# A change to a kernel

A Trainium2 kernel in raw Bass. Each change is traced through the code before it is run; then its result is given, and at the end why.

## The inputs

From the reference program:

~~~python
D_MODEL = 2048
BATCH = 1
SEQ = 512
DEPTH = 2
N_A_LAYERS = DEPTH // 2
N_B_LAYERS = DEPTH - N_A_LAYERS
EPS = 1e-6
ROPE_THETA = 500000.0
Q_BLOCK = 128
NEG = -1e30
MLA_HEADS = 16
MLA_Q_LORA = 512
MLA_KV_LORA = 512
MLA_NOPE = 128
MLA_ROPE = 64
MLA_QK = MLA_NOPE + MLA_ROPE
MLA_V = 128
MLA_WIDTH = MLA_HEADS * MLA_V
MLA_IN = MLA_Q_LORA + MLA_KV_LORA + MLA_ROPE + MLA_WIDTH
SWA_HEADS = 32
SWA_KV_HEADS = 8
SWA_GROUP = SWA_HEADS // SWA_KV_HEADS
SWA_HEAD_DIM = 64
SWA_ROPE = SWA_HEAD_DIM // 4
SWA_WINDOW = 128
SWA_WIDTH = SWA_HEADS * SWA_HEAD_DIM
SWA_KV_WIDTH = SWA_KV_HEADS * SWA_HEAD_DIM
SWA_IN = 2 * SWA_WIDTH
kernel_name = 'yoco_mla_swa_sink_hybrid'
_drawn_inputs = setup_inputs
def setup_inputs(seed: int = 0) -> dict:
    key = jax.random.key(seed)
    ks = jax.random.split(key, 24)
    f32 = jnp.float32
    def w(k, shape, fan_in):
        return jax.random.normal(k, shape, f32) * (fan_in ** -0.5)
    def gain(k, shape):
        return 1.0 + 0.02 * jax.random.normal(k, shape, f32)
    nA, nB = N_A_LAYERS, N_B_LAYERS
    x = jax.random.normal(ks[0], (BATCH, SEQ, D_MODEL), f32)
    offsets = jax.random.randint(ks[1], (BATCH, 1), 0, 4096, dtype=jnp.int32)
    positions = offsets + jnp.arange(SEQ, dtype=jnp.int32)[None, :]
    return {
        'x': x,
        'positions': positions,
        'a_norm': gain(ks[2], (nA, D_MODEL)),
        'a_w_in': w(ks[3], (nA, D_MODEL, MLA_IN), D_MODEL),
        'a_q_latent_norm': gain(ks[4], (nA, MLA_Q_LORA)),
        'a_w_q_up': w(ks[5], (nA, MLA_Q_LORA, MLA_HEADS * MLA_QK), MLA_Q_LORA),
        'a_kv_latent_norm': gain(ks[6], (nA, MLA_KV_LORA)),
        'a_w_kv_up': w(ks[7], (nA, MLA_KV_LORA, MLA_HEADS * (MLA_NOPE + MLA_V)), MLA_KV_LORA),
        'a_q_head_norm': gain(ks[8], (nA, MLA_QK)),
        'a_k_head_norm': gain(ks[9], (nA, MLA_QK)),
        'a_w_o': w(ks[10], (nA, MLA_WIDTH, D_MODEL), MLA_WIDTH),
        'kv_norm': gain(ks[11], (D_MODEL,)),
        'kv_w': w(ks[12], (D_MODEL, 2 * SWA_KV_WIDTH), D_MODEL),
        'kv_k_head_norm': gain(ks[13], (SWA_HEAD_DIM,)),
        'b_norm': gain(ks[14], (nB, D_MODEL)),
        'b_w_in': w(ks[15], (nB, D_MODEL, SWA_IN), D_MODEL),
        'b_q_head_norm': gain(ks[16], (nB, SWA_HEAD_DIM)),
        'b_sinks': 0.5 * jax.random.normal(ks[17], (nB, SWA_HEADS), f32),
        'b_w_o': w(ks[18], (nB, SWA_WIDTH, D_MODEL), SWA_WIDTH),
    }
def setup_inputs(seed=0):
    import zlib
    import numpy as np
    out = dict(_drawn_inputs(seed))
    spreads = {}
    factors = {'a_norm': 8.0,
     'a_q_latent_norm': 8.0,
     'a_kv_latent_norm': 8.0,
     'a_q_head_norm': 8.0,
     'a_k_head_norm': 8.0,
     'kv_norm': 8.0,
     'kv_k_head_norm': 8.0,
     'b_norm': 8.0,
     'b_q_head_norm': 8.0,
     'b_sinks': 196.972}
    for name, (base, spread) in spreads.items():
        noise = np.random.default_rng([zlib.crc32(name.encode()), seed]).standard_normal(out[name].shape)
        drawn = base * np.exp(spread * noise) if base else spread * noise
        out[name] = __import__('jax').numpy.asarray(drawn.astype(out[name].dtype))
    for name, factor in factors.items():
        out[name] = (out[name] * factor).astype(out[name].dtype)
    return out
~~~

## The kernel

This version passes the check below. Parts that the changes do not touch are left out, as marked.

~~~python
from contextlib import ExitStack
import concourse.bass as bass
from concourse import mybir
import numpy as np
ALU = mybir.AluOpType
ACT = mybir.ActivationFunctionType
F32 = mybir.dt.float32
F32R = mybir.dt.float32r
BF16 = mybir.dt.bfloat16
I32 = mybir.dt.int32
AX_X = mybir.AxisListType.X
P = 128
S = 512
TT = S // P
D = 2048
KD = D // P
# ... lines 17 to 19 left out
TWO_PI = 2.0 * np.pi
A_HEADS = 16
LORA = 512
KL = LORA // P
NOPE = 128
ROPE = 64
QK = NOPE + ROPE
VD = 128
KVW = NOPE + VD
A_SCALE = QK ** -0.5
A_GATE0 = 2 * LORA + ROPE
B_HEADS = 32
B_KV = 8
B_GRP = B_HEADS // B_KV
HD = 64
# ... lines 35 to 63 left out
PT_OFF = [0, 512, 896, 1152]
PT_W = [S - P * t for t in range(TT)]
# ... lines 66 to 69 left out
def two_pi_parts():
    parts, rest = [], TWO_PI
    for _ in range(3):
# ... lines 73 to 86 left out
def trunk(nc, x, positions, a_norm, a_w_in, a_q_latent_norm, a_w_q_up, a_kv_latent_norm, a_w_kv_up,
          a_q_head_norm, a_k_head_norm, a_w_o, kv_norm, kv_w, kv_k_head_norm, b_norm, b_w_in,
          b_q_head_norm, b_sinks, b_w_o, og_a_dram, og_b_dram, out):
    with ExitStack() as ctx:
        base = (nc.sbuf_base + 31) // 32 * 32
        ctx.enter_context(nc.sbuf_tensor("arena", [P, ARENA // 4], F32))
        def place(offset, *buffers):
            made = []
            for name, shape, dt in buffers:
                width = int(np.prod(shape[1:])) * (2 if dt == BF16 else 4)
                made.append(nc.alloc_sbuf_tensor_at(name, shape, dt, offset=base + offset))
                offset += (width + 31) // 32 * 32
            assert offset <= ARENA - 64, (buffers[-1][0], offset)
            return *made, offset
        (x_hi, x_lo, w_hi, w_lo, raw, ident, ident_bf, mask, ones, gcol, g_qn, g_kn, g_bk, g_bq, sink,
         rope_cc, rope_ss, r_bc, rx, rx2, latm, lat, ssx, ms, ss8, m8, r8, nmx, den, esk, rden, sk4,
         em, exps, sq_acc, sqt, junk, free) = place(
            0, ("x_hi", [P, KD, S], F32R), ("x_lo", [P, KD, S], F32R), ("w_hi", [P, RING, BW], F32R),
            ("w_lo", [P, RING, BW], F32R), ("raw", [P, NRAW, UW], F32), ("ident", [P, P], F32),
            ("ident_bf", [P, P], BF16), ("mask", [P, 2 * P], BF16), ("ones", [P, P], F32),
            ("gcol", [P, 56], F32), ("g_qn", [P, QK], F32), ("g_kn", [P, QK], F32), ("g_bk", [P, HD], F32),
            ("g_bq", [P, HD], F32), ("sink", [P, 2, B_HEADS], F32), ("rope_cc", [P, TT, ROPE], F32),
            ("rope_ss", [P, TT, ROPE], F32), ("r_bc", [P, S], F32), ("rx", [P, TT], F32),
            ("rx2", [P, TT], F32), ("latm", [P, 8], F32), ("lat", [P, 8], F32), ("ssx", [P, TT], F32),
            ("ms", [P, 8], F32), ("ss8", [P, 32], F32), ("m8", [P, 32], F32), ("r8", [P, 32], F32),
            ("nmx", [P, 16], F32), ("den", [P, 16], F32), ("esk", [P, 16], F32), ("rden", [P, 16], F32),
# ... lines 113 to 144 stand in the diff
        ft_ps = [bank("ft_ps0"), bank("ft_ps1")]
        gate_ps, o_ps = bank("gate_ps"), bank("o_ps")
        s_ps = [bank("s_ps0"), bank("s_ps1")]
        t_ps = [bank("t_ps0"), bank("t_ps1")]
        pv_ps = [o_ps, gate_ps]
        def sem(name):
            return ctx.enter_context(nc.semaphore(name))
        ld = [sem(f"ld{n}") for n in range(NRAW)]
        ld_x = [sem(f"ld_x{t}") for t in range(TT)]
        s_small, s_small2, s_chain_p, s_chain_d = sem("s_small"), sem("s_small2"), sem("s_chain_p"), sem("s_chain_d")
        s_scaled, s_hi, s_lo, s_ft = sem("s_scaled"), sem("s_hi"), sem("s_lo"), sem("s_ft")
        s_const, s_rows, s_rows_t, s_gcol = sem("s_const"), sem("s_rows"), sem("s_rows_t"), sem("s_gcol")
        s_red, s_sin, s_tab = sem("s_red"), sem("s_sin"), sem("s_tab")
        s_xt, s_xhi, s_xlo, s_ssx, s_rx = sem("s_xt"), sem("s_xhi"), sem("s_xlo"), sem("s_ssx"), sem("s_rx")
        s_csq, s_chi, s_clo, s_cacc = sem("s_csq"), sem("s_chi"), sem("s_clo"), sem("s_cacc")
        s_krrow, s_krt, s_kr, s_krrot, s_em = sem("s_krrow"), sem("s_krt"), sem("s_kr"), sem("s_krrot"), sem("s_em")
        s_statp, s_latm, s_lat = sem("s_statp"), sem("s_latm"), sem("s_lat")
        s_diag, s_rbp, s_rbc = sem("s_diag"), sem("s_rbp"), sem("s_rbc")
        s_score, s_max, s_exp, s_rden, s_pn = sem("s_score"), sem("s_max"), sem("s_exp"), sem("s_rden"), sem("s_pn")
        s_up, s_upev, s_m8, s_r8, s_norm = sem("s_up"), sem("s_upev"), sem("s_m8"), sem("s_r8"), sem("s_norm")
        s_krope, s_qprod, s_qrope, s_vcur = sem("s_krope"), sem("s_qprod"), sem("s_qrope"), sem("s_vcur")
        s_pt, s_pt_a, s_pt_d = sem("s_pt"), sem("s_pt_a"), sem("s_pt_d")
        s_qk, s_qk_a, s_qk_d = sem("s_qk"), sem("s_qk_a"), sem("s_qk_d")
        s_pv, s_gate, s_tanh, s_silu, s_og, s_ogst = (sem("s_pv"), sem("s_gate"), sem("s_tanh"), sem("s_silu"),
                                                      sem("s_og"), sem("s_ogst"))
        s_res, s_x1, s_x1sq, s_x1hi, s_x1lo, s_acc = (sem("s_res"), sem("s_x1"), sem("s_x1sq"), sem("s_x1hi"),
                                                      sem("s_x1lo"), sem("s_acc"))
        s_r1 = sem("s_r1")
        s_ftt, s_ftr, s_fev = sem("s_ftt"), sem("s_ftr"), sem("s_fev")
        s_ksq, s_kred, s_km, s_kpow, s_kn, s_kprod, s_kro = (sem("s_ksq"), sem("s_kred"), sem("s_km"), sem("s_kpow"),
                                                             sem("s_kn"), sem("s_kprod"), sem("s_kro"))
# ... lines 176 to 182 stand in the diff
        s_ptb, s_ptb_a, s_ptb_d, s_pvb = sem("s_ptb"), sem("s_ptb_a"), sem("s_ptb_d"), sem("s_pvb")
        s_gb, s_tb, s_lb, s_ogb, s_ogbst = sem("s_gb"), sem("s_tb"), sem("s_lb"), sem("s_ogb"), sem("s_ogbst")
        s_yr, s_y, s_ytr, s_yev = sem("s_yr"), sem("s_y"), sem("s_ytr"), sem("s_yev")
        s_st = [sem("s_st0"), sem("s_st1")]
        def blk(t, w):
            return t.rearrange("p (r w) -> p r w", w=w)
# ... lines 189 to 194 left out
        def _(sp):
            def load(c, more, per, dst_w, src):
# ... lines 197 to 200 left out
                sp.dma_start(blk(raw[:, c % NRAW, 0:n], dst_w), src).then_inc(ld[c % NRAW], 16)
# ... lines 202 to 241 left out
            for n in range(10):
                w, col = (w_in_b, n - 4) if n in (4, 5) else (w_kv, n if n < 4 else n - 2)
# ... lines 244 to 246 left out
            def body_b(g, last):
                for r in range(2):
                    load_tile(2 * (B_B + 2 + r) + OGU - 8, g, 2, w_in_b, (2 * g - 2 + r) * P + B_GATE0)
                for r in range(2):
                    col = (2 * g + r) * P + B_GATE0 if last else (2 * g + 2 + r) * P
# ... lines 252 to 283 left out
        def _(pool):
# ... lines 285 to 289 left out
            def scale(c, more, per, col, w, skip=0):
# ... lines 291 to 331 left out
            for r in range(2):
                ins = nc.gpsimd.tensor_tensor(latm[:, 4 * r:4 * r + 4], latm[:, 4 * r:4 * r + 4], rx2[:, :], ALU.mult)
# ... lines 334 to 336 left out
            for r in range(2):
                ins = nc.gpsimd.tensor_tensor(lat[:, 4 * r:4 * r + 4], latm[:, 4 * r:4 * r + 4], rx[:, :], ALU.mult)
            ins.then_inc(s_lat, 1)
            def rope_a(src, dst, prod_sem, prod, out_sem):
# ... lines 341 to 346 left out
                nc.gpsimd.tensor_tensor(dst, a_p1[:, :, :], a_p2[:, :, :], ALU.add).then_inc(out_sem, 1)
            pool.wait_ge(s_kr, 1)
            pool.wait_ge(s_tab, 1)
            link(nc.gpsimd.tensor_tensor(kr_g[:, :, :], kr[:, :, :],
                                         g_kn[:, NOPE:QK].unsqueeze(1).to_broadcast([P, TT, ROPE]), ALU.mult))
            chain[0] += 1
            rope_a(kr_g[:, :, :], kr_rot[:, :, :], s_chain_p, chain[0], s_krrot)
            pool.wait_ge(s_krrot, 1)
            def norm_a(i):
# ... lines 356 to 362 stand in the diff
                rope_a(a_tok[:, :, NOPE:QK], a_tok[:, :, NOPE:QK], s_qprod, i + 1, s_qrope)
            def p_norm(h, t):
                pool.wait_ge(s_rden, 4 * h + t + 1)
                w = P * (t + 1)
                v = prob[:, P_OFF[t]:P_OFF[t] + w]
# ... lines 368 to 370 left out
            scale(2 * B_G0, 0, 1, 0, P)
            nc.gpsimd.tensor_copy(v_cur[:, :, :], a_tok[:, :, 2 * QK:2 * QK + VD]).then_inc(s_vcur, 1)
# ... lines 373 to 424 left out
            def norm_b(g, tiles):
# ... lines 426 to 428 left out
                for r in range(2):
                    ins = nc.gpsimd.tensor_copy(k_dup[:, :, r * HD:(r + 1) * HD], kvb[:, :, bass.ds(g * HD, HD)])
# ... lines 431 to 470 left out
        def _(act):
            def copy(dst, src):
                return nc.scalar.activation(dst, src, ACT.Copy)
# ... lines 474 to 508 left out
            nc.scalar.activation(rope_cc[:, :, 0:ROPE // 2], red_c[:, :, :], ACT.Sin).then_inc(s_sin, 1)
            def latent(l, j, r):
# ... lines 511 to 514 left out
                copy(c_hi[:, n, :], ft_ps[r][:, :]).then_inc(s_chi, 1)
            for l in range(2):
                for j in range(4):
# ... lines 518 to 521 left out
                    elif n == 9:
                        hi(2 * B_UP0, 0, 1, 1, KL * QK, 0, s_ft, ft_done(7))
                        hi(2 * B_UP0 + 1, 0, 1, 1, UW, 0, s_ft, ft_done(7))
            def up_out(i, t):
# ... lines 526 to 543 stand in the diff
                nc.scalar.activation(prob[:, P_OFF[t]:P_OFF[t] + w], s_ps[t % 2][:, 0:w], ACT.Exp,
                                     bias=nmx[:, t:t + 1], accum_out=den[:, t:t + 1]).then_inc(s_exp, 1)
            def pt_out(h):
                for kt in (0, 2):
                    act.wait_ge(s_pt, 4 * h + kt + 1)
                    copy(prob_t[:, PT_OFF[kt]:PT_OFF[kt] + PT_W[kt]], t_ps[0][:, 0:PT_W[kt]]).then_inc(s_pt_a, 1)
            def tanh_a(h):
                act.wait_ge(s_gate, h + 1)
                nc.scalar.activation(silu[:, :], gate[:, :], ACT.Tanh, scale=0.5).then_inc(s_tanh, 1)
            act.wait_ge(s_lat, 1)
            for t in range(TT):
# ... lines 555 to 562 stand in the diff
                up_out(i, 0)
                exps_a(h, 0)
# ... lines 565 to 571 left out
                up_out(i, 3)
                if not last:
# ... lines 574 to 582 stand in the diff
            h = A_HEADS - 1
            exps_a(h, 0)
            hi(2 * B_GL, 0, 1, 0, UW, 0, s_up, 4 * A_HEADS)
            exps_a(h, 1)
            hi(2 * B_GL + 1, 0, 1, 0, UW, 0, s_up, 4 * A_HEADS)
# ... lines 588 to 590 left out
            def hi_og(u0, j0, j1):
                for j in range(j0, j1):
                    c = og_unit(u0, j)
                    act.wait_ge(ld[c % NRAW], loads(c))
                    copy(og_hi[:, 2 * j:2 * j + 2, :], blk(raw[:, c % NRAW, :], S)).then_inc(s_hi, 1)
# ... lines 596 to 601 left out
            def x1_out(j, r):
# ... lines 603 to 605 left out
                copy(x_hi[:, j, :], sqt[:, r, :]).then_inc(s_x1hi, 1)
            act.wait_ge(s_acc, 1)
            for r in range(2):
                act.wait_ge(s_x1, r + 1)
                nc.scalar.activation((silu if r else gate)[:, :], sqt[:, r, :], ACT.Square).then_inc(s_x1sq, 1)
                copy(x_hi[:, r, :], sqt[:, r, :]).then_inc(s_x1hi, 1)
# ... lines 612 to 619 left out
            def ft_out(n, f, r, first=False):
                act.wait_ge(s_ft, ft_done(f))
                if not first:
                    act.wait_ge(s_ftr, n - 1)
# ... lines 624 to 633 stand in the diff
                    hi_tile(2 * (B_KQV + n + 2) + OGU, 0, 1, 1 - n % 2, UNSCALED, F_KQV + 3 + n)
                if n == 8:
                    kt_out(0)
                    qt_out(0)
            def exps_b(c, hh):
                act.wait_ge(s_nmb, c + 1)
                for n in range(TT):
                    if n == 0:
                        src, dst = s_ps[0][:, 0:P], probb[:, 0, P:2 * P]
                    else:
                        src = (s_ps[0][:, P:3 * P], s_ps[1][:, 0:2 * P], s_ps[1][:, 2 * P:4 * P])[n - 1]
# ... lines 645 to 647 left out
                nc.scalar.activation(esk[:, 4 * hh:4 * hh + 4], nmx[:, 4 * hh:4 * hh + 4], ACT.Exp,
                                     bias=sk4[:, 1, hh:hh + 1]).then_inc(s_expb, 1)
            def ptb_out(c):
                act.wait_ge(s_ptb, 2 * c + 1)
                copy(probb_t[:, 0:S], t_ps[0][:, :]).then_inc(s_ptb_a, 1)
            def tanh_b(n):
                act.wait_ge(s_gb, n + 1)
                nc.scalar.activation(silu[:, :], gate[:, :], ACT.Tanh, scale=0.5).then_inc(s_tb, 1)
# ... lines 656 to 711 left out
        def _(dve):
# ... lines 713 to 751 left out
            for t in range(TT):
                ins = nc.vector.tensor_scalar(angle[:, t, :], inv[:, :], pos[:, t:t + 1], None, ALU.mult)
            link(ins)
            for quarter, dst in ((0.0, red_s), (0.25, red_c)):
                link(nc.vector.tensor_scalar(turn[:, :, :], angle[:, :, :], 1.0 / TWO_PI, quarter, ALU.mult, ALU.add))
                link(nc.vector.tensor_scalar(turn[:, :, :], turn[:, :, :], MAGIC, MAGIC, ALU.add, ALU.subtract))
                src = angle
                for part in two_pi_parts():
                    link(nc.vector.scalar_tensor_tensor(out=red[:, :, :], in0=turn[:, :, :], scalar=-part,
                                                        in1=src[:, :, :], op0=ALU.mult, op1=ALU.add))
                    src = red
# ... lines 763 to 787 left out
            def spread(count):
                for t in range(TT):
                    ins = nc.vector.tensor_scalar(diag[:, t, :], ident[:, :], rx[:, t:t + 1], None, ALU.mult)
                ins.then_inc(s_diag, 1)
            dve.wait_ge(s_ft, ft_done(8))
            nc.vector.tensor_copy(kr_row[:, :], ft_ps[0][0:ROPE, :]).then_inc(s_krrow, 1)
            dve.wait_ge(s_statp, 1)
            nc.vector.tensor_copy(latm[:, :], t_ps[1][:, 0:8]).then_inc(s_latm, 1)
# ... lines 796 to 798 left out
            nc.vector.tensor_tensor(kr[:, :, :], blk(t_ps[0][:, 0:TT * ROPE], ROPE),
                                    rx[:, :].unsqueeze(2).to_broadcast([P, TT, ROPE]), ALU.mult).then_inc(s_kr, 1)
# ... lines 801 to 804 left out
            link(nc.vector.tensor_tensor(sq_kr, kr[:, :, :], kr[:, :, :], ALU.mult))
            link(nc.vector.tensor_reduce(em[:, 4:8], sq_kr, AX_X, ALU.add))
            nc.vector.tensor_scalar(em[:, 4:8], em[:, 4:8], 1.0 / QK, EPS, ALU.mult, ALU.add).then_inc(s_em, 1)
            def means_a(i):
                dve.wait_ge(s_upev, 4 * i + 4)
                nc.vector.scalar_tensor_tensor(out=m8[:, 0:8], in0=ss8[:, 0:8], scalar=1.0 / QK, in1=em[:, :],
                                               op0=ALU.mult, op1=ALU.add).then_inc(s_m8, 1)
            def norm_a(i):
                dve.wait_ge(s_r8, i + 1)
# ... lines 814 to 829 stand in the diff
                                        negate=True).then_inc(s_max, 1)
            def rden_a(h, t):
                dve.wait_ge(s_exp, 4 * h + t + 1)
                nc.vector.reciprocal(rden[:, t:t + 1], den[:, t:t + 1]).then_inc(s_rden, 1)
            def pt_out(h, kt):
                dve.wait_ge(s_pt, 4 * h + kt + 1)
                nc.vector.tensor_copy(prob_t[:, PT_OFF[kt]:PT_OFF[kt] + PT_W[kt]],
                                      t_ps[1][:, 0:PT_W[kt]]).then_inc(s_pt_d, 1)
# ... lines 838 to 851 left out
            means_a(0)
# ... lines 853 to 860 stand in the diff
                max_a(h, 1)
# ... lines 862 to 870 left out
                if not last:
                    lo(2 * B_UP1, i, 1, 0, KL * QK)
                    lo(2 * B_UP1 + 1, i, 1, 0, UW)
                pt_out(h, 1)
# ... lines 875 to 883 stand in the diff
            body_a(A_HEADS - 1, True)
            h = A_HEADS - 1
# ... lines 886 to 896 left out
            def lo_og(u0, j0, j1):
                for j in range(j0, j1):
                    c = og_unit(u0, j)
# ... lines 900 to 906 stand in the diff
            dve.wait_ge(s_score, 4 * A_HEADS)
# ... lines 908 to 942 left out
            nc.vector.tensor_copy(latm[:, 0:TT], t_ps[1][:, 0:TT]).then_inc(s_latm, 1)
# ... lines 944 to 949 left out
            def means_b(g):
# ... lines 951 to 954 left out
                nc.vector.tensor_scalar(m8[:, 0:16], ss8[:, 0:16], 1.0 / HD, EPS, ALU.mult, ALU.add).then_inc(s_qm, 1)
            def norm_b(g):
                v = q_tok[:, :, :].rearrange("p t (h d) -> p (t h) d", d=HD)
                dve.wait_ge(s_qpow, g + 1)
                nc.vector.tensor_tensor(v, v, r8[:, 0:16].unsqueeze(2).to_broadcast([P, 16, HD]),
                                        ALU.mult).then_inc(s_qs, 1)
# ... lines 961 to 973 stand in the diff
                if n == 1:
                    dve.wait_ge(s_rbp, 2)
                    nc.vector.tensor_copy(r_bc[:, :], gate_ps[:, :]).then_inc(s_rbc, 1)
                elif n == 4:
                    dve.wait_ge(s_ksq, 1)
                    nc.vector.tensor_reduce(ss8[:, :], ksq[:, :, :].rearrange("p t (h d) -> p (t h) d", d=HD), AX_X,
                                            ALU.add).then_inc(s_kred, 1)
                    dve.wait_ge(s_kred, 1)
                    nc.vector.tensor_scalar(m8[:, :], ss8[:, :], 1.0 / HD, EPS, ALU.mult, ALU.add).then_inc(s_km, 1)
                elif n == 5:
                    dve.wait_ge(s_kpow, 1)
                    for t in range(TT):
# ... lines 986 to 988 left out
                        ins = nc.vector.tensor_tensor(v, v, g_bk[:, :].unsqueeze(1).to_broadcast([P, B_KV, HD]), ALU.mult)
                    ins.then_inc(s_kn, 1)
# ... lines 991 to 1019 left out
            def sinks_b(g):
                for r in range(2):
                    ins = nc.vector.tensor_copy(sk4[:, r, :], sink[:, r, bass.ds(g * B_GRP, B_GRP)])
# ... lines 1023 to 1036 left out
            def body_b(g):
# ... lines 1038 to 1053 left out
                ft_tok(9 + 2 * g, 1, q_tok[:, :, P:2 * P])
# ... lines 1055 to 1057 left out
                means_b(g)
                max_b(c + 3, 3)
# ... lines 1060 to 1069 stand in the diff
                body_b(g)
            c0, n0 = 4 * B_KV - 4, 2 * B_KV - 2
# ... lines 1072 to 1082 left out
            dve.wait_ge(s_qt, 2 * B_KV)
            dve.wait_ge(s_kt, B_KV)
# ... lines 1085 to 1108 left out
        def _(pe):
            pe.sem_inc(s_ft, RING)
            def split_mm(dst, hi_a, lo_a, hi_b, lo_b, first, last):
                nc.tensor.matmul(dst, hi_a, hi_b, start=first, stop=False)
                nc.tensor.matmul(dst, hi_a, lo_b, start=False, stop=False)
                return nc.tensor.matmul(dst, lo_a, hi_b, start=False, stop=last)
            def tile(dst, slot, src_hi, src_lo, k0, k1):
                for k in range(k0, k1):
                    w = slice(k * P, (k + 1) * P)
                    mm = split_mm(dst[:, :], w_hi[:, slot, w], w_lo[:, slot, w], src_hi[:, k, :], src_lo[:, k, :],
# ... lines 1119 to 1130 left out
            for n in range(4 * TT):
# ... lines 1132 to 1136 left out
                for f in range(4):
                    mm = nc.tensor.transpose(banks[n % 4][:, f * P:(f + 1) * P],
# ... lines 1139 to 1150 left out
            def token_sums(n, count):
                for r in range(n):
                    for t in range(TT):
                        mm = nc.tensor.matmul(t_ps[1][:, 4 * r + t:4 * r + t + 1], sq_acc[:, r, t * P:(t + 1) * P],
                                              ones[:, 0:1], start=True, stop=True)
                mm.then_inc(s_statp, 1)
            def spread():
                for t in range(TT):
                    mm = nc.tensor.matmul(gate_ps[:, t * P:(t + 1) * P], ones[:, :], diag[:, t, :], start=True, stop=True)
# ... lines 1160 to 1164 left out
            for t in range(TT):
                mm = nc.tensor.transpose(t_ps[0][:, t * ROPE:(t + 1) * ROPE], kr_row[:, t * P:(t + 1) * P],
                                         ident[0:ROPE, 0:ROPE])
            mm.then_inc(s_krt, 1)
            pe.wait_ge(s_diag, 1)
            spread()
            def up(i, t, slot):
# ... lines 1172 to 1174 left out
                tok = slice(t * P, (t + 1) * P)
                for k in range(KL):
                    w = slice(k * QK, (k + 1) * QK)
                    split_mm(dst[:, 0:QK], c_hi[:, k, tok], c_lo[:, k, tok], w_hi[:, slot, w], w_lo[:, slot, w],
                             k == 0, k == KL - 1)
                for k in range(KL):
                    w = slice(UW + k * KVW, UW + (k + 1) * KVW)
                    mm = split_mm(dst[:, QK:QK + KVW], c_hi[:, KL + k, tok], c_lo[:, KL + k, tok], w_hi[:, slot, w],
# ... lines 1183 to 1198 stand in the diff
                for t in range(kt, TT):
                    mm = nc.tensor.transpose(t_ps[kt % 2][:, (t - kt) * P:(t - kt + 1) * P],
                                             prob[:, P_OFF[t] + kt * P:P_OFF[t] + (kt + 1) * P], ident[:, :])
                mm.then_inc(s_pt, 1)
            def pv(h, kt):
                mm = nc.tensor.matmul(o_ps[:, kt * P:S], v_cur[:, kt, :], prob_t[:, PT_OFF[kt]:PT_OFF[kt] + PT_W[kt]],
                                      start=kt == 0, stop=kt == TT - 1)
                if kt == TT - 1:
                    mm.then_inc(s_pv, 1)
# ... lines 1208 to 1213 left out
            pe.wait_ge(s_kr, 1)
            pe.wait_ge(s_norm, 1)
# ... lines 1216 to 1230 stand in the diff
            def gate_and_probs(h, c, more, slot):
                split_ready(c, more, 1)
# ... lines 1233 to 1246 left out
            def body_a(i, last):
# ... lines 1248 to 1254 left out
                pe.wait_ge(s_norm, i + 1)
                qk(i, 0)
# ... lines 1257 to 1270 stand in the diff
            h = A_HEADS - 1
            for t in range(TT):
                attend_a(h, t)
            gate_and_probs(h, 2 * B_GL, 0, 0)
            pe.wait_ge(s_vcur, A_HEADS)
            for kt in range(TT):
                pv(h, kt)
# ... lines 1278 to 1283 left out
            pe.wait_ge(s_upev, 4 * A_HEADS)
# ... lines 1285 to 1291 left out
            def transpose_tile(n, r):
                pe.wait_ge(s_ftt, n + 1)
                for t in range(TT):
                    mm = nc.tensor.transpose(t_ps[r][:, t * P:(t + 1) * P], ftt[:, r, t * P:(t + 1) * P], ident[:, :])
# ... lines 1296 to 1315 left out
            def kt(g):
                for t in range(TT):
                    mm = nc.tensor.transpose(t_ps[0][:, t * P:(t + 1) * P], k_dup[:, t, :], ident[:, :])
# ... lines 1319 to 1325 stand in the diff
                r = n % 2
                pe.wait_ge(s_ftt, n - 1)
# ... lines 1328 to 1335 left out
            tile(ft_ps[1], 0, x_hi, x_lo, 8, 11)
            pe.wait_ge(s_kdup, 1)
# ... lines 1338 to 1360 stand in the diff
                for kb in (0, 1) if r == 0 else (2, 3):
                    at = kb % 2 * 2 * P
                    mm = nc.tensor.transpose(t_ps[r][:, at:at + P], probb[:, kb, P:2 * P], ident[:, :])
                    if kb < TT - 1:
                        mm = nc.tensor.transpose(t_ps[r][:, at + P:at + 2 * P], probb[:, kb + 1, 0:P], ident[:, :])
                mm.then_inc(s_ptb, 1)
            def pvb(c, hh):
                part = slice(HD * (hh % 2), HD * (hh % 2) + HD)
                dst = pv_ps[hh // 2]
                pe.wait_ge(s_ptb_a, c + 1)
                pe.wait_ge(s_ptb_d, c + 1)
                for n in range(TT):
                    mm = nc.tensor.matmul(dst[part, n * P:(n + 1) * P], v_g[:, n, :],
                                          probb_t[:, 2 * n * P:(2 * n + 1) * P], start=True, stop=n == 0)
                    if n:
                        mm = nc.tensor.matmul(dst[part, n * P:(n + 1) * P], v_g[:, n - 1, :],
                                              probb_t[:, (2 * n - 1) * P:2 * n * P], start=False, stop=True)
# ... lines 1378 to 1385 stand in the diff
                    dst = ft_ps[j % 2]
                    score_b(c + j, j)
                    if j >= 2:
                        pe.wait_ge(s_ftt, 9 + 2 * g + j - 2)
# ... lines 1390 to 1394 left out
                    if j == 2:
                        pe.wait_ge(s_ptb_d, c + 2)
# ... lines 1397 to 1401 left out
                    tile(dst, slot, x_hi, x_lo, 6, 8)
# ... lines 1403 to 1410 stand in the diff
                    tile(dst, slot, x_hi, x_lo, 11, 13)
                    pe.wait_ge(s_pnb, c + j + 1)
                    if j == 1:
                        pe.wait_ge(s_fev, 9 + 2 * g)
# ... lines 1415 to 1422 stand in the diff
                    if j == 0:
                        pe.wait_ge(s_vg, g)
                    pvb(c + j, j)
# ... lines 1426 to 1433 stand in the diff
                if k0 < 8 < k1:
# ... lines 1435 to 1462 left out
            def y_transpose(n, r):
                pe.wait_ge(s_y, n + 1)
                for t in range(TT):
                    mm = nc.tensor.transpose(t_ps[r][:, t * P:(t + 1) * P], sqt[:, r, t * P:(t + 1) * P], ident[:, :])
# ... lines 1467 to 1497 left out
        args.append(nc.dram_tensor(n, (KD, P, S), _mybir.dt.float32, kind="Internal").ap())
# ... lines 1499 to 1502 left out
~~~

## The check

Each version is built for the chip and then run in the instruction-level simulator with its race detector on. The run must end, and the outputs must be finite and agree with the reference within bounds. A version can fail by a data race, a semaphore race, a deadlock, NaN or inf, wrong values, a read of memory that it has not written, or a refusal by the build. The simulator fills memory that was never written with NaN and refuses most reads of bytes that still belong to an earlier tile.

## Change 1, to the kernel above

~~~diff
--- before.py
+++ after.py
@@ -113,32 +113,33 @@
             ("sk4", [P, 2, B_GRP], F32), ("em", [P, 8], F32), ("exps", [P, 32], F32),
             ("sq_acc", [P, 2, S], F32), ("sqt", [P, 2, S], F32), ("junk", [P, S], F32))
         c_hi, c_lo, a0 = place(free, ("c_hi", [P, 2 * KL, S], F32R), ("c_lo", [P, 2 * KL, S], F32R))
-        a_tok, a_p1, a_p2, q_t, k_t, qr_t, kr_t, prob, prob_t, v_cur, a1 = place(
+        a_tok, a_p1, a_p2, q_hi, q_lo, k_hi, k_lo, qr_s, kr_h, kr_l, prob, prob_t, v_cur, a1 = place(
             a0, ("a_tok", [P, TT, 2 * QK + VD], F32), ("a_p1", [P, TT, ROPE], F32),
-            ("a_p2", [P, TT, ROPE], F32), ("q_t", [P, S], F32),
-            ("k_t", [P, S], F32), ("qr_t", [ROPE, S], F32), ("kr_t", [ROPE, S], F32),
+            ("a_p2", [P, TT, ROPE], F32), *((n, [P, S], F32R) for n in ("q_hi", "q_lo", "k_hi", "k_lo")),
+            ("qr_s", [P, S], F32R), ("kr_h", [P, S], F32R), ("kr_l", [P, S], F32R),
             ("prob", [P, 1280], F32), ("prob_t", [P, 1280], F32), ("v_cur", [P, TT, VD], F32))
+        K0 = QK + ROPE
         x_tok, x1 = place(a0, ("x_tok", [P, TT, D], F32))
-        tail = max(a1, x1)
+        live = free + 8 * KD * S * 3 // 4
+        tail = max(a1, x1, live + 41 * 512)
         gate, silu, og, a2 = place(tail, ("gate", [P, S], F32), ("silu", [P, S], F32), ("og", [P, S], F32))
-        kr_g, kr_rot, _ = place(a2, ("kr_g", [P, TT, ROPE], F32), ("kr_rot", [P, TT, ROPE], F32))
+        kr_rot, _ = place(a2, ("kr_rot", [P, TT, ROPE], F32))
         g_row, pos_row, pos_rowf, pos, inv, turn, red, fix, angle, red_s, red_c, _ = place(
             tail, ("g_row", [56, P], F32), ("pos_row", [TT, P], I32), ("pos_rowf", [TT, P], F32),
             ("pos", [P, TT], F32), ("inv", [P, ROPE // 2], F32),
             *((n, [P, TT, ROPE // 2], F32) for n in ("turn", "red", "fix", "angle", "red_s", "red_c")))
         diag, kr_row, _ = place(tail, ("diag", [P, TT, P], F32), ("kr_row", [ROPE, S], F32))
-        kr, _ = place(tail + 4 * 2 * S, ("kr", [P, TT, ROPE], F32))
+        kr, kr_g, _ = place(tail + 4 * 2 * S, ("kr", [P, TT, ROPE], F32), ("kr_g", [P, TT, ROPE], F32))
         og_hi, og_lo, og_end = place(free, ("og_hi", [P, KD, S], F32R), ("og_lo", [P, KD, S], F32R))
         assert og_end <= tail
         kvb, ftt, ksq, p1, p2, p3, p4, q_tok, k_dup, b0 = place(
             free, ("kvb", [P, TT, 2 * B_KV * HD], F32), ("ftt", [P, 2, S], F32), ("ksq", [P, TT, S], F32),
             *((f"p{n}", [P, TT, B_KV, BH], F32) for n in range(1, 5)), ("q_tok", [P, TT, B_GRP * HD], F32),
             ("k_dup", [P, TT, 2 * HD], F32))
-        live = free + 8 * KD * S - 14 * 1024 - 512
         assert b0 <= live
-        k_tg, q_t2, probb, probb_t, v_g, b1 = place(
-            live, ("k_tg", [P, S], F32), ("q_t2", [P, 2, S], F32), ("probb", [P, TT, 2 * P], F32),
-            ("probb_t", [P, 7 * P], F32), ("v_g", [P, TT, HD], F32))
+        k_h, k_l, q_st, probb, probb_t, v_g, b1 = place(
+            live, ("k_h", [P, S], F32R), ("k_l", [P, S], F32R), ("q_st", [P, B_GRP, S], F32R),
+            ("probb", [P, TT, 2 * P], F32), ("probb_t", [P, 7 * P], F32), ("v_g", [P, TT, HD], F32))
         assert b1 <= tail
         def bank(name):
             return ctx.enter_context(nc.psum_tensor(name, [P, S], F32))
@@ -176,7 +177,7 @@
         s_qsq, s_qred, s_qm, s_qpow, s_qs, s_qn = (sem("s_qsq"), sem("s_qred"), sem("s_qm"), sem("s_qpow"),
                                                    sem("s_qs"), sem("s_qn"))
         s_qp, s_qro, s_kdup, s_vg = sem("s_qp"), sem("s_qro"), sem("s_kdup"), sem("s_vg")
-        s_kt, s_kt_a, s_qt, s_qt_a, s_qt_d = sem("s_kt"), sem("s_kt_a"), sem("s_qt"), sem("s_qt_a"), sem("s_qt_d")
+        s_kt, s_kt_a, s_kt_d, s_qt, s_qt_a, s_qt_d = sem("s_kt"), sem("s_kt_a"), sem("s_kt_d"), sem("s_qt"), sem("s_qt_a"), sem("s_qt_d")
         s_sb, s_mxb, s_skb, s_nmb, s_expb, s_denb, s_rdb, s_pnb = (
             sem("s_sb"), sem("s_mxb"), sem("s_skb"), sem("s_nmb"), sem("s_expb"), sem("s_denb"), sem("s_rdb"),
             sem("s_pnb"))
@@ -356,7 +357,7 @@
                 pool.wait_ge(s_m8, i + 1)
                 nc.gpsimd.tensor_tensor(r8[:, 0:8], m8[:, 0:8], exps[:, 0:8], ALU.pow).then_inc(s_r8, 1)
                 pool.wait_ge(s_r8, i + 1)
-                nc.gpsimd.tensor_tensor(a_tok[:, :, NOPE + QK:2 * QK], kr_rot[:, :, :],
+                nc.gpsimd.tensor_tensor(a_tok[:, :, QK:K0], kr_rot[:, :, :],
                                         r8[:, 4:8].unsqueeze(2).to_broadcast([P, TT, ROPE]),
                                         ALU.mult).then_inc(s_krope, 1)
                 pool.wait_ge(s_norm, i + 1)
@@ -526,18 +527,21 @@
                 act.wait_ge(s_up, 4 * i + t + 1)
                 src = ft_ps[t % 2]
                 nc.scalar.activation(a_tok[:, t, 0:QK], src[:, 0:QK], ACT.Copy, scale=lat[:, t:t + 1])
-                kv = blk(a_tok[:, t, NOPE:NOPE + 2 * QK], QK)[:, :, ROPE:QK]
-                nc.scalar.activation(kv, blk(src[:, QK:QK + KVW], NOPE), ACT.Copy, scale=lat[:, 4 + t:5 + t])
+                nc.scalar.activation(a_tok[:, t, K0:K0 + KVW], src[:, QK:QK + KVW], ACT.Copy, scale=lat[:, 4 + t:5 + t])
                 nc.scalar.activation(sqt[:, t % 2, 0:QK], src[:, 0:QK], ACT.Square, scale=lat[:, t:t + 1],
                                      accum_out=ss8[:, t:t + 1])
                 nc.scalar.activation(sqt[:, t % 2, QK:QK + NOPE], src[:, QK:QK + NOPE], ACT.Square, scale=lat[:, 4 + t:5 + t],
                                      accum_out=ss8[:, 4 + t:5 + t]).then_inc(s_upev, 1)
-            def q_out(i):
-                act.wait_ge(s_qk, 4 * i + 1)
-                copy(q_t[:, :], t_ps[0][:, :]).then_inc(s_qk_a, 1)
-            def qr_out(i):
-                act.wait_ge(s_qk, 4 * i + 3)
-                copy(qr_t[:, :], t_ps[0][0:ROPE, :]).then_inc(s_qk_a, 1)
+            def qk_high(i):
+                act.wait_ge(s_qk, 3 * i + 1)
+                copy(q_hi[:, :], t_ps[0][:, :]).then_inc(s_qk_a, 1)
+                act.wait_ge(s_qk, 3 * i + 2)
+                copy(k_hi[:, :], t_ps[1][:, :]).then_inc(s_qk_a, 1)
+                act.wait_ge(s_qk, 3 * i + 3)
+                copy(qr_s[0:ROPE, :], s_ps[0][0:ROPE, :]).then_inc(s_qk_a, 1)
+                copy(kr_h[ROPE:P, :], s_ps[0][ROPE:P, :]).then_inc(s_qk_a, 1)
+                act.wait_ge(s_qk_a, 5 * i + 4)
+                copy(kr_h[0:ROPE, :], kr_h[ROPE:P, :].bitcast(F32)).then_inc(s_qk_a, 1)
             def exps_a(h, t):
                 act.wait_ge(s_max, 4 * h + t + 1)
                 w = P * (t + 1)
@@ -555,8 +559,7 @@
                 up_out(0, t)
             hi(2 * B_UP1, 0, 1, 0, KL * QK, 0, s_ft, ft_done(8))
             hi(2 * B_UP1 + 1, 0, 1, 0, UW, 0, s_ft, ft_done(8))
-            q_out(0)
-            qr_out(0)
+            qk_high(0)
             def body_a(i, last):
                 h = i - 1
                 act.wait_ge(s_vcur, i)
@@ -574,9 +577,8 @@
                     hi(2 * B_UP1, i, 1, 0, KL * QK, 0, s_up, 4 * i + 4)
                     hi(2 * B_UP1 + 1, i, 1, 0, UW, 0, s_up, 4 * i + 4)
                 pt_out(h)
-                q_out(i)
+                qk_high(i)
                 tanh_a(h)
-                qr_out(i)
             with act.Fori(1, A_HEADS - 1) as i:
                 body_a(i, False)
             body_a(A_HEADS - 1, True)
@@ -624,10 +626,12 @@
                 copy(ftt[:, r, :], ft_ps[r][:, :]).then_inc(s_ftt, 1)
             def kt_out(g):
                 act.wait_ge(s_kt, g + 1)
-                copy(k_tg[:, :], t_ps[0][:, :]).then_inc(s_kt_a, 1)
+                copy(k_h[:, :], t_ps[0][:, :]).then_inc(s_kt_a, 1)
             def qt_out(g):
-                act.wait_ge(s_qt, 2 * g + 1)
-                copy(q_t2[:, 0, :], t_ps[0][:, :]).then_inc(s_qt_a, 1)
+                for r in range(2):
+                    act.wait_ge(s_qt, 2 * g + r + 1)
+                    copy(q_st[0:HD, 2 * r, :], s_ps[r][0:HD, :])
+                    copy(q_st[HD:P, 2 * r + 1, :], s_ps[r][HD:P, :]).then_inc(s_qt_a, 1)
             for n in range(10):
                 ft_out(n, F_KQV + n, n % 2, n < 2)
                 if n < 9:
@@ -814,16 +818,21 @@
                 for t in range(TT):
                     nc.vector.scalar_tensor_tensor(out=a_tok[:, t, 0:QK], in0=a_tok[:, t, 0:QK],
                                                    scalar=r8[:, t:t + 1], in1=g_qn[:, :], op0=ALU.mult, op1=ALU.mult)
-                    ins = nc.vector.scalar_tensor_tensor(out=a_tok[:, t, QK:QK + NOPE], in0=a_tok[:, t, QK:QK + NOPE],
+                    ins = nc.vector.scalar_tensor_tensor(out=a_tok[:, t, K0:K0 + NOPE], in0=a_tok[:, t, K0:K0 + NOPE],
                                                          scalar=r8[:, 4 + t:5 + t], in1=g_kn[:, 0:NOPE],
                                                          op0=ALU.mult, op1=ALU.mult)
                 ins.then_inc(s_norm, 1)
-            def k_out(i):
-                dve.wait_ge(s_qk, 4 * i + 2)
-                nc.vector.tensor_copy(k_t[:, :], t_ps[1][:, :]).then_inc(s_qk_d, 1)
-            def kr_out(i):
-                dve.wait_ge(s_qk, 4 * i + 4)
-                nc.vector.tensor_copy(kr_t[:, :], t_ps[1][0:ROPE, :]).then_inc(s_qk_d, 1)
+            def rest(dst, src, high):
+                return nc.vector.tensor_tensor(dst, src, high.bitcast(F32), ALU.subtract)
+            def qk_low(i):
+                dve.wait_ge(s_qk_a, 5 * i + 1)
+                rest(q_lo[:, :], t_ps[0][:, :], q_hi[:, :])
+                dve.wait_ge(s_qk_a, 5 * i + 2)
+                rest(k_lo[:, :], t_ps[1][:, :], k_hi[:, :])
+                dve.wait_ge(s_qk_a, 5 * i + 4)
+                rest(qr_s[ROPE:P, :], s_ps[0][0:ROPE, :], qr_s[0:ROPE, :])
+                rest(kr_l[ROPE:P, :], s_ps[0][ROPE:P, :], kr_h[ROPE:P, :])
+                rest(kr_l[0:ROPE, :], s_ps[0][ROPE:P, :], kr_h[ROPE:P, :]).then_inc(s_qk_d, 1)
             def max_a(h, t):
                 dve.wait_ge(s_score, 4 * h + t + 1)
                 nc.vector.tensor_reduce(nmx[:, t:t + 1], s_ps[t % 2][:, 0:P * (t + 1)], AX_X, ALU.max,
@@ -853,8 +862,7 @@
             norm_a(0)
             lo(2 * B_UP1, 0, 1, 0, KL * QK)
             lo(2 * B_UP1 + 1, 0, 1, 0, UW)
-            k_out(0)
-            kr_out(0)
+            qk_low(0)
             def body_a(i, last):
                 h = i - 1
                 max_a(h, 0)
@@ -875,9 +883,8 @@
                 norm_a(i)
                 pt_out(h, 3)
                 gate_a(h)
-                k_out(i)
+                qk_low(i)
                 silu_a(h)
-                kr_out(i)
                 og_a(h)
             with dve.Fori(1, A_HEADS - 1) as i:
                 body_a(i, False)
@@ -900,7 +907,7 @@
                     dve.wait_ge(s_hi, c + 1)
                     nc.vector.tensor_tensor(og_lo[:, 2 * j:2 * j + 2, :], blk(raw[:, c % NRAW, :], S),
                                             og_hi[:, 2 * j:2 * j + 2, :].bitcast(F32), ALU.subtract).then_inc(s_lo, 1)
-            dve.wait_ge(s_qk, 4 * A_HEADS)
+            dve.wait_ge(s_qk, 3 * A_HEADS)
             dve.wait_ge(s_vcur, A_HEADS)
             lo_og(U_OGA, 0, 2)
             pt_out(h, 1)
@@ -961,13 +968,19 @@
                 dve.wait_ge(s_qs, g + 1)
                 nc.vector.tensor_tensor(v, v, g_bq[:, :].unsqueeze(1).to_broadcast([P, 16, HD]),
                                         ALU.mult).then_inc(s_qn, 1)
-            def qt_out(g):
-                dve.wait_ge(s_qt, 2 * g + 2)
-                nc.vector.tensor_copy(q_t2[:, 1, :], t_ps[1][:, :]).then_inc(s_qt_d, 1)
+            def kt_out(g):
+                dve.wait_ge(s_kt_a, g + 1)
+                rest(k_l[:, :], t_ps[0][:, :], k_h[:, :]).then_inc(s_kt_d, 1)
+            def qt_out(g, r):
+                dve.wait_ge(s_qt_a, 2 * g + r + 1)
+                rest(q_st[HD:P, 2 * r, :], s_ps[r][0:HD, :], q_st[0:HD, 2 * r, :])
+                rest(q_st[0:HD, 2 * r + 1, :], s_ps[r][HD:P, :], q_st[HD:P, 2 * r + 1, :]).then_inc(s_qt_d, 1)
             for n in range(10):
                 dst, col = (q_tok, n - 4) if n in (4, 5) else (kvb, n if n < 4 else n - 2)
                 if n == 9:
-                    qt_out(0)
+                    kt_out(0)
+                    for r in range(2):
+                        qt_out(0, r)
                 ft_tok(n, n % 2, dst[:, :, col * P:(col + 1) * P])
                 if n < 9:
                     lo_tile(2 * (B_KQV + n + 2) + OGU, 0, 1, 1 - n % 2)
@@ -1060,10 +1073,12 @@
                 gate_b(2 * g - 2, f0 + 2, 0)
                 norm_b(g)
                 prob_b(c + 3, 3)
+                kt_out(g)
                 og_b(2 * g - 2, 0, 4 * g - 2)
                 lo_tile(2 * B_B + OGU, g, 2, 1)
-                qt_out(g)
+                qt_out(g, 0)
                 ptb_out(c + 3)
+                qt_out(g, 1)
                 gate_b(2 * g - 1, f0 + 3, 1)
                 og_b(2 * g - 1, 1, 4 * g)
             with dve.Fori(1, B_KV) as g:
@@ -1183,16 +1198,17 @@
                                   w_lo[:, slot, w], k == 0, k == KL - 1)
                 mm.then_inc(s_up, 1)
             def qk(i, n):
-                col, w = ((0, NOPE), (QK, NOPE), (NOPE, ROPE), (QK + NOPE, ROPE))[n]
+                col, dst = ((0, t_ps[0]), (K0, t_ps[1]), (NOPE, s_ps[0]))[n]
                 for t in range(TT):
-                    mm = nc.tensor.transpose(t_ps[n % 2][0:w, t * P:(t + 1) * P], a_tok[:, t, col:col + w], ident[:, :])
+                    mm = nc.tensor.transpose(dst[:, t * P:(t + 1) * P], a_tok[:, t, col:col + P], ident[:, :])
                 mm.then_inc(s_qk, 1)
             def score(h, t):
                 w = P * (t + 1)
                 tok = slice(t * P, w)
                 dst = s_ps[t % 2]
-                nc.tensor.matmul(dst[:, 0:w], q_t[:, tok], k_t[:, 0:w], start=True, stop=False)
-                nc.tensor.matmul(dst[:, 0:w], qr_t[:, tok], kr_t[:, 0:w], start=False, stop=False)
+                split_mm(dst[:, 0:w], q_hi[:, tok], q_lo[:, tok], k_hi[:, 0:w], k_lo[:, 0:w], True, False)
+                nc.tensor.matmul(dst[:, 0:w], qr_s[:, tok], kr_h[:, 0:w], start=False, stop=False)
+                nc.tensor.matmul(dst[:, 0:w], qr_s[:, tok], kr_l[:, 0:w], start=False, stop=False)
                 nc.tensor.matmul(dst[:, tok], ident_bf[:, :], mask[:, P:2 * P], start=False,
                                  stop=True).then_inc(s_score, 1)
             def pt(h, kt):
@@ -1216,15 +1232,12 @@
             qk(0, 0)
             qk(0, 1)
             pe.wait_ge(s_qrope, 1)
-            pe.wait_ge(s_qk_a, 1)
+            pe.wait_ge(s_krope, 1)
             qk(0, 2)
-            pe.wait_ge(s_krope, 1)
-            pe.wait_ge(s_qk_d, 1)
-            qk(0, 3)
             def attend_a(h, t):
                 if t == 0:
-                    pe.wait_ge(s_qk_a, 2 * h + 2)
-                    pe.wait_ge(s_qk_d, 2 * h + 2)
+                    pe.wait_ge(s_qk_a, 5 * h + 5)
+                    pe.wait_ge(s_qk_d, h + 1)
                 if t >= 2:
                     pe.wait_ge(s_exp, 4 * h + t - 1)
                 score(h, t)
@@ -1257,14 +1270,11 @@
                 qk(i, 1)
                 pe.wait_ge(s_vcur, i)
                 pv(h, 0)
+                pv(h, 1)
                 pe.wait_ge(s_qrope, i + 1)
-                pe.wait_ge(s_qk_a, 2 * i + 1)
-                pv(h, 1)
+                pe.wait_ge(s_krope, i + 1)
                 qk(i, 2)
-                pe.wait_ge(s_krope, i + 1)
-                pe.wait_ge(s_qk_d, 2 * i + 1)
                 pv(h, 2)
-                qk(i, 3)
                 pv(h, 3)
             with pe.Fori(1, A_HEADS) as i:
                 body_a(i, False)
@@ -1319,7 +1329,7 @@
                 mm.then_inc(s_kt, 1)
             def qt(g, r):
                 for t in range(TT):
-                    mm = nc.tensor.transpose(t_ps[r][:, t * P:(t + 1) * P], q_tok[:, t, r * P:(r + 1) * P], ident[:, :])
+                    mm = nc.tensor.transpose(s_ps[r][:, t * P:(t + 1) * P], q_tok[:, t, r * P:(r + 1) * P], ident[:, :])
                 mm.then_inc(s_qt, 1)
             pe.wait_ge(s_latm, 2)
             for n in range(2, 10):
@@ -1338,23 +1348,21 @@
             pe.wait_ge(s_fev, 9)
             kt(0)
             tile(ft_ps[1], 0, x_hi, x_lo, 11, 14)
-            pe.wait_ge(s_kt_a, 1)
             pe.wait_ge(s_qro, 1)
             qt(0, 0)
             qt(0, 1)
             tile(ft_ps[1], 0, x_hi, x_lo, 14, KD)
-            pe.wait_ge(s_qt_d, 1)
+            pe.wait_ge(s_ftt, 10)
             transpose_tile(9, 1)
             def score_b(c, hh):
-                part = slice(HD * (hh % 2), HD * (hh % 2) + HD)
                 for n in range(TT):
                     lo_k = max(n - 1, 0) * P
                     hi_k = (n + 1) * P
                     w = hi_k - lo_k
                     at = (0, P, 0, 2 * P)[n]
                     dst = s_ps[n // 2][:, at:at + w]
-                    nc.tensor.matmul(dst, q_t2[part, hh // 2, n * P:(n + 1) * P], k_tg[part, lo_k:hi_k],
-                                     start=True, stop=False)
+                    nc.tensor.matmul(dst, q_st[:, hh, n * P:(n + 1) * P], k_h[:, lo_k:hi_k], start=True, stop=False)
+                    nc.tensor.matmul(dst, q_st[:, hh, n * P:(n + 1) * P], k_l[:, lo_k:hi_k], start=False, stop=False)
                     mm = nc.tensor.matmul(dst, ident_bf[:, :], mask[:, 2 * P - w:2 * P], start=False, stop=True)
                 mm.then_inc(s_sb, 1)
             def ptb(c, r):
@@ -1378,8 +1386,8 @@
                 mm.then_inc(s_pvb, 1)
             def body_b(g):
                 c = 4 * g - 4
-                pe.wait_ge(s_qt_a, g)
-                pe.wait_ge(s_qt_d, g)
+                pe.wait_ge(s_qt_d, 2 * g)
+                pe.wait_ge(s_kt_d, g)
                 for j in range(4):
                     slot = (j + 1) % 2
                     u = 2 * B_B + 2 * j + OGU - 8
@@ -1403,8 +1411,7 @@
                     split_ready(u + 1, g, 2)
                     tile(dst, slot, x_hi, x_lo, 8, 11)
                     if j == 3:
-                        pe.wait_ge(s_kt_a, g + 1)
-                        pe.wait_ge(s_ptb_d, c + 3)
+                        pe.wait_ge(s_expb, c + 4)
                         pe.wait_ge(s_qro, g + 1)
                         qt(g, 0)
                         qt(g, 1)
@@ -1415,8 +1422,7 @@
                     if j == 2:
                         pe.wait_ge(s_fev, 10 + 2 * g)
                     if j == 3:
-                        pe.wait_ge(s_qt_a, g + 1)
-                        pe.wait_ge(s_qt_d, g + 1)
+                        pe.wait_ge(s_kt_d, g + 1)
                     ptb(c + j, 0)
                     ptb(c + j, 1)
                     tile(dst, slot, x_hi, x_lo, 13, KD)
@@ -1426,8 +1432,8 @@
             with pe.Fori(1, B_KV) as g:
                 body_b(g)
             c0 = 4 * B_KV - 4
-            pe.wait_ge(s_qt_a, B_KV)
-            pe.wait_ge(s_qt_d, B_KV)
+            pe.wait_ge(s_qt_d, 2 * B_KV)
+            pe.wait_ge(s_kt_d, B_KV)
             def gate_tile(r, k0, k1):
                 if k0 % 8 == 0:
                     split_ready(2 * (B_GLB + r) + OGU + k0 // 8, 0, 1)
~~~

### Trace

1. The diff, hunk by hunk.
 - Placement: F32R `q_hi/q_lo/k_hi/k_lo` and full-height `qr_s/kr_h/kr_l` replace four F32 tiles. `K0 = 256`. `live` and `tail` change. `kr_g` moves behind `kr`. B gets `k_h`, `k_l`, `q_st`.
 - `s_kt_d` is added.
 - Pool: k-rope goes to `a_tok[:, :, QK:K0]`.
 - ACT A: one `K0:K0+KVW` copy, and `qk_high` with five increments of `s_qk_a` per head.
 - DVE A: k norm at `K0`, `qk_low` with one `s_qk_d` per head, and tail wait `3 * A_HEADS`.
 - ACT/DVE B: `kt_out` and `qt_out` split high and low, with q read from `s_ps`.
 - PE A: three transposes, the third into `s_ps[0]`; scores are five products plus the mask, counting the three of `split_mm`.
 - PE B: `qt` goes into `s_ps`, scores use two products, and the waits change.

2. Space. Relative to `free`, `a0` is 32768. The A buffers add 8192 + 2048 + 8192 + 6144 + 5120 + 5120 + 2048 = 36864, so `a1` = 69632, and `x1` = 65536. `live` = 49152. B needs 2048 + 2048 + 8192 + 4096 + 3584 + 1024 = 20992 = 41*512, so `b1` = 70144 = `tail`, and `b1 <= tail` holds with equality. The last byte is tail + 6144 + 1024 = 77312, against 73728 before. `ARENA`, `RING`, `BW`, `NRAW` and `UW` are left out, so the total cannot be formed; growth is 3584 bytes.

3. Does `b0 <= live` survive the move down by 1536? Without the p buffers b0 is 16384 + 4096 + 8192 + 4096 + 2048 = 34816. With BH = 8 they add 4096, and with 16 they add 8192. Either leaves b0 at most 43008. BH itself is not printed.

4. `a_tok` is 512 wide: q 0:192, k-rope 192:256, k-nope 256:384, v 384:512. `v_cur` reads `2 * QK:2 * QK + VD` = 384:512, which is right. The transpose at `NOPE` takes 128:256, giving q-rope in rows 0..63 and k-rope in rows 64..127. The columns match what `qk_high` reads.

5. Is the A algebra whole? `split_mm` gives hi·hi + hi·lo + lo·hi. `qr_s` is [q hi; q lo], `kr_h` is [hi; hi], `kr_l` is [lo; lo], so two products form all four rope terms. `start` is True only on the first matmul and `stop` only on the mask. Every half is written: `kr_h[0:ROPE]` is copied from the upper half after `wait_ge(s_qk_a, 5 * i + 4)`, and DVE writes both halves of `kr_l`.

6. Operand rules. Each `rest` has one PSUM input and one SBUF input, so there is never a second PSUM tensor. Partition starts are 0 or 64. Outputs to SBUF are F32R, as in the existing low parts, with the high part read by `bitcast(F32)`. Nothing is refused here.

7. Bank sharing in A. Head 0: ACT reads t_ps[0] and counts 1, and DVE reads t_ps[0] only after 1, while ACT is on t_ps[1]. DVE reads t_ps[1] after 2, while ACT is on s_ps[0]. DVE touches s_ps[0] after 4, when ACT's last s_ps[0] read has counted; the fifth copy is SBUF only. For head 7 the values are 36, 37, 39; for head 15 they are 76, 77, 79. ACT and DVE never meet in a bank, which matters since read against read also collides.

8. Who frees s_ps[0] before `qk(i, 2)`? Its last reader is `exps_a(h, 2)`. `p_norm` follows `s_rden`, which follows `s_exp`, and the probabilities that `pt` transposes are that output. PE's own wait on `s_pn` is in left-out lines, but the transposed data already required it. Then `score(i, 0)` waits `s_qk_a` 5i+5 and `s_qk_d` i+1, the last DVE read. `pt` into t_ps comes after those waits.

9. Can ACT overwrite `q_hi` while PE still scores head h? The copy waits `s_qk` 3i+1, incremented by a transpose issued after those scores. TensorE matmuls complete in program order. DVE's lows follow through `s_qk_a`. For `a_tok`, `up_out(i)` comes after ACT has seen `s_qk` 3i, so old transposes have read it.

10. Deadlock in A. ACT in `qk_high(i)` needs `qk(i, 2)`, which needs `s_vcur` i, `s_qrope` and `s_krope`. Pool needs `s_norm`, which DVE raised in `norm_a(i)` before `gate_a` and `qk_low`. ACT's later `tanh_a(h)` needs `gate_a(h)`, which DVE issues before `qk_low(i)`. DVE's `silu_a` then follows the tanh. No cycle.

11. `kr_g` now covers tail+5120..6144, inside `og`. The setup buffers end at tail+4768 and `kr_row` at tail+4096. Its reads precede `s_krrot`, then `s_krope`, then `qk`, and the first `og` comes after all these. `kr_rot` sits past `og` and survives all heads.

12. Aliasing with `og_lo`, 4096 bytes per j. j 0..1 covers only `a_tok`, guarded by `s_qk` 48 = 3*16 and `s_vcur`. All A score operands lie in j 2..5, after `wait_ge(s_score, 4 * A_HEADS)`; `prob` and `prob_t` moved upward, toward later j. For layer B, old `live` began inside j = 4 and new `live` begins exactly at j = 4. The later j now meet `q_st` where `probb` stood, which dies earlier. The exact later waits are left out.

13. B algebra. `k_dup` makes both halves of `k_h` and `k_l` equal. Even heads hold hi at 0:64 and lo at 64:128, odd heads the reverse. `q_st·k_h + q_st·k_l` is the full product for both.

14. B waits, g = 1 (c = 0). The start waits are `s_qt_d` 2 and `s_kt_d` 1, both given by the prologue. The removed `wait_ge(s_ptb_d, c + 3)` guarded t_ps[1]; `pvb(c + 2, 2)` already waits `s_ptb_d` c+3, so `ptb(c + 3, 1)` is ordered. `ptb(c + 3, 0)` waits `s_kt_d` g+1, after both readers of `kt(g)`. `qt` waits `s_expb` c+4 = 4 before overwriting s_ps. The last trip g = 7 has c = 24 and waits 28; the tail waits 16 and 8.

15. Does `s_expb` c+4 before `qt` lock up? ACT would have to run `exps_b(c + 3)` before `qt_out(g)`. ACT's body is left out. DVE's printed order is `max_b`, `norm_b`, `prob_b(c + 3, 3)`, `kt_out`, `qt_out(g, 0)`, `ptb_out`, `qt_out(g, 1)`, which fits exps first; nothing printed shows a cycle. In the prologue, DVE at n = 9 waits for ACT's copies made at n == 8, and PE issues `qt(0, ·)` before needing `s_ftt` 10.

16. Weighing. Layout, algebra, bank use and counts agree. Remaining risk lies in unseen `ARENA` and in ACT's B order. The riskiest new access is the transposes into s_ps, closed in A by `wait_ge(s_qk_d, h + 1)` and in B by `wait_ge(s_expb, c + 4)` with `wait_ge(s_qt_d, 2 * g)`. The forecast is a pass.

Verdict before the run: it passes the check (chance of passing: 80 in 100).

### Result

The version passed the check.

## Why change 1 passed

A near version failed with a data race:

~~~text
PsumBankConflict: PSUM bank conflict (core 0): DVE READ(s_ps0) and the earlier Activation READ(s_ps0) both use PSUM bank 4, partitions 64-95, and nothing orders them: the earlier instruction is Activation instruction #92 and engine DVE is only synchronized with Activation instructions through #91.
Prior Instruction I-1265 : ACT Activation out=[dt.float32r@kr_h_96_set:[[512, 64], [1, 512]]] in=[dt.float32@s_ps0_set+32768:[[512, 64], [1, 512]], 0, 1, 0] func=ActivationFunctionType.Copy  update:S[s_qk_a]++1
[cut]
~~~

From that version to this one:

~~~diff
--- before.py
+++ after.py
@@ -541,5 +541,6 @@
                 copy(qr_s[0:ROPE, :], s_ps[0][0:ROPE, :]).then_inc(s_qk_a, 1)
                 copy(kr_h[ROPE:P, :], s_ps[0][ROPE:P, :]).then_inc(s_qk_a, 1)
-                copy(kr_h[0:ROPE, :], s_ps[0][ROPE:P, :]).then_inc(s_qk_a, 1)
+                act.wait_ge(s_qk_a, 5 * i + 4)
+                copy(kr_h[0:ROPE, :], kr_h[ROPE:P, :].bitcast(F32)).then_inc(s_qk_a, 1)
             def exps_a(h, t):
                 act.wait_ge(s_max, 4 * h + t + 1)
@@ -829,7 +830,6 @@
                 dve.wait_ge(s_qk_a, 5 * i + 2)
                 rest(k_lo[:, :], t_ps[1][:, :], k_hi[:, :])
-                dve.wait_ge(s_qk_a, 5 * i + 3)
+                dve.wait_ge(s_qk_a, 5 * i + 4)
                 rest(qr_s[ROPE:P, :], s_ps[0][0:ROPE, :], qr_s[0:ROPE, :])
-                dve.wait_ge(s_qk_a, 5 * i + 4)
                 rest(kr_l[ROPE:P, :], s_ps[0][ROPE:P, :], kr_h[ROPE:P, :])
                 rest(kr_l[0:ROPE, :], s_ps[0][ROPE:P, :], kr_h[ROPE:P, :]).then_inc(s_qk_d, 1)
~~~

The version passed. The place most likely to break was `s_ps[0]`, whose rope transposes are read by both ACT and DVE. The Trainium skill's PSUM page says two engines on one bank and quadrant collide, reads against reads included, and the hardware does not arbitrate.

In the near version the fifth ACT copy, `copy(kr_h[0:ROPE, :], s_ps[0][ROPE:P, :])`, read `s_ps[0]` again after the increment to 5i+4. DVE waited for only 5i+4 and then read the same rows. The message names ACT I-1265, with a `kr_h` output and an `s_ps0_set+32768` input of 64 partitions. It says DVE is synchronized through #91, while that copy is #92. The DVE instruction is not printed; likely it is `rest(kr_l[ROPE:P, :], ...)`, the first to read partitions 64 and up after that wait.

Here the fifth copy reads `kr_h[ROPE:P, :].bitcast(F32)` from SBUF, after ACT's own `wait_ge(s_qk_a, 5 * i + 4)` that orders its read after the fourth copy. DVE waits for 5i+4 before its first `s_ps[0]` read. Thus ACT's last `s_ps[0]` read is the one that wait covers: 4 for head 0, 39 for head 7, 79 for head 15. The rule comes from the skill page and the message.

The trace in hindsight. The forecast was right. Step 7 decided it: "DVE touches s_ps[0] after 4, when ACT's last s_ps[0] read has counted; the fifth copy is SBUF only", exactly the point where the near version raced. The recount gives the same 69632, 70144, 77312 and 3584 bytes, and the same waits 36, 37, 39 and 28, 16, 8. Steps 2, 3, 12 and 15 leaned on left-out lines: `ARENA`, `BH`, the later `og_lo` waits, and ACT's layer B order. The result settles these doubts for the build and the simulator. Steps 8 and 9 also relied on PE lines only partly printed. A chip run is not run.

To carry over. When one PSUM bank is split into high and low parts by ACT and DVE, list every ACT read of that bank and check that DVE's wait covers the last one, since two reads of one bank and quadrant also collide.
